# A change to a kernel

A Trainium2 kernel in raw Bass. Each change is traced through the code before it is run; then its result is given, and at the end why.

## The inputs

From the reference program:

~~~python
D_MODEL = 1024
BATCH = 1
SEQ = 512
DEPTH = 2
CTX_LEN = 256
GRID_W = 64
N_EVEN = (DEPTH + 1) // 2
N_ODD = DEPTH // 2
EPS = 1e-6
D_FOURIER = D_MODEL // 2
N_FOURIER_GROUPS = 4
FOURIER_GROUP_DIM = D_FOURIER // N_FOURIER_GROUPS
D_HYENA = D_MODEL // 2
HYENA_EMB_DIM = 33
HYENA_BANDS = (HYENA_EMB_DIM - 1) // 2
HYENA_FILTER_WIDTH = 64
HYENA_TARGET = 1e-2
HYENA_FAST_DECAY_PCT = 0.3
HYENA_SLOW_DECAY_PCT = 1.5
HYENA_MIN_DECAY = math.log(HYENA_TARGET) / HYENA_FAST_DECAY_PCT
HYENA_MAX_DECAY = math.log(HYENA_TARGET) / HYENA_SLOW_DECAY_PCT
MLA_HEADS = 16
Q_LORA_RANK = 256
KV_LORA_RANK = 128
QK_NOPE_DIM = 64
QK_ROPE_DIM = 32
V_HEAD_DIM = 64
QK_HEAD_DIM = QK_NOPE_DIM + QK_ROPE_DIM
ROPE_THETA = 10000.0
Q_BLOCK = 128
D_FF = 2816
N_MEM = 256
DA_HEADS = 4
DA_HEAD_DIM = 64
DA_V_DIM = 2 * DA_HEAD_DIM
DA_WIDTH = DA_HEADS * DA_V_DIM
HG_HEADS = 4
HG_DK = 128
HG_DV = 128
HG_WIDTH = HG_HEADS * HG_DV
HG_CHUNK = 64
HG_MIN_FORGET = 1e-20
MX_HEADS = 4
CONV_W = 3
def setup_inputs(seed=0):
    out = dict(first_inputs(seed))
    for name, value in second_inputs(seed + 1).items():
        if name != "x":
            out[name + "_2"] = value
    return out
def setup_inputs(seed=0):
    import zlib
    import numpy as np
    out = dict(_drawn_inputs(seed))
    spreads = {}
    factors = {'ctx': 3.252,
     'norm1': 7.996,
     'norm2': 33.733,
     'b_mod': 3.244,
     'ffn_conv_b': 64.0,
     'hy_conv_b': 8.0,
     'hy_filt_b1': 8.0,
     'hy_filt_b2': 8.0,
     'hy_filt_b3': 8.0,
     'hy_freq': 8.0,
     'mla_q_a_norm': 63.108,
     'mla_kv_a_norm': 64.0,
     'mla_q_norm': 58.258,
     'mla_k_norm': 64.0,
     'da_lambda_2': 3.129,
     'da_norm_g_2': 33.149,
     'hg_lb_fwd_2': 8.0,
     'hg_lb_bwd_2': 8.0,
     'hg_norm_g_2': 29.293,
     'conv_b_2': 6.651,
     'mem_2': 4.727,
     'w_mem_kv_2': 4.661}
    for name, (base, spread) in spreads.items():
        noise = np.random.default_rng([zlib.crc32(name.encode()), seed]).standard_normal(out[name].shape)
        drawn = base * np.exp(spread * noise) if base else spread * noise
        out[name] = __import__('jax').numpy.asarray(drawn.astype(out[name].dtype))
    for name, factor in factors.items():
        out[name] = (out[name] * factor).astype(out[name].dtype)
    return out
~~~

## The kernel

This version passes the check below. Parts that the changes do not touch are left out, as marked.

~~~python
import math
from contextlib import ExitStack
from functools import partial
import numpy as np
import concourse.bass as bass
from concourse import mybir
ALU = mybir.AluOpType
ACT = mybir.ActivationFunctionType
AX = mybir.AxisListType.X
F32 = mybir.dt.float32
F32R = mybir.dt.float32r
I32 = mybir.dt.int32
U8 = mybir.dt.uint8
D = 1024
S = 512
# ... lines 16 to 18 left out
EPS = 1e-6
# ... lines 20 to 23 left out
SPLITS = 3
# ... lines 25 to 38 left out
ROWS = {"mla_q_norm": 0, "mla_k_norm": 96, "da_norm_g_2": 192, "hg_norm_g_2": 448, "da_lambda_2": 704}
NROW = 1216
class Steps:
# ... lines 42 to 44 left out
    def up(self, *key):
        self.n += 1
        if key:
            assert Steps.counted or key not in self.value, key
            self.value[key] = self.n
        return self.sem, 1
    def at(self, *key):
        if not Steps.counted:
            return self.sem, self.value.get(key, 0)
        return self.sem, self.value[key]
    def now(self):
        return self.sem, self.n
    def mark(self, *key):
        self.value[key] = self.n
# ... lines 59 to 67 left out
class Banks:
# ... lines 69 to 71 left out
    def start(self):
        self.turn, self.holder, self.kept = list(range(8)), [None] * 8, set()
        self.place, self.former = {}, {}
    def take(self, *key):
        b = next(x for x in self.turn if x not in self.kept)
        self.turn.remove(b)
# ... lines 78 to 83 stand in the diff
        self.empty[key] = (steps.sem, steps.n)
        return up
    def free(self, *key):
        before = self.former[key]
        if before is None:
            return None, 0
        return self.empty[before] if Steps.counted else (None, 0)
class Nothing:
    def __getattr__(self, name):
        return self
    def __call__(self, *args, **kw):
        return self
# ... lines 96 to 98 left out
    def wait_ge(self, sem, value):
        if value > self.met.get(id(sem), 0):
            self.met[id(sem)] = value
            self.e.wait_ge(sem, value)
# ... lines 103 to 107 left out
class VectorE(Engine):
    def __init__(self, e):
# ... lines 110 to 112 left out
        self.reciprocal, self.memset, self.copy_predicated = e.reciprocal, e.memset, e.copy_predicated
        self.tensor_tensor_scan = e.tensor_tensor_scan
class ScalarE(Engine):
    def __init__(self, e):
        super().__init__(e)
        self.copy, self.activation, self.mul = e.copy, e.activation, e.mul
# ... lines 119 to 122 left out
class Ring:
    def __init__(self, tile, sems):
        self.tile, self.sems, self.splits = tile, sems, []
        self.order, self.place, self.freed, self.beside = [], {}, {}, {}
# ... lines 127 to 134 left out
    def ask(self, upto):
        while self.asked < min(upto, len(self.splits)):
            src, n = self.splits[self.asked]
            self.place[self.asked] = self.raw(src, n)
            self.asked += 1
    def next(self):
        self.p += 1
        self.ask(self.p + SPLITS)
        return self.p - 1
    def here(self, name):
        at = self.beside.setdefault(self.n, [])
# ... lines 146 to 153 left out
        up = steps.up(*name)
# ... lines 155 to 160 left out
        self.key, self.units = key, units
        self.last, self.kt = units[-1][0], units[-1][2]
class Linear:
# ... lines 164 to 172 left out
    def rows(self, src, n0, n1, kt, per=8, k0=0, kind="n"):
# ... lines 174 to 178 left out
def last_of(gen):
    for _ in gen:
        pass
def program(nc, dr, out):
    ctx = ExitStack()
    with ctx:
# ... lines 185 to 188 left out
        X = sb("X", [128, 8, S])
        CX = sb("CX", [128, 8, SC])
        ringt = sb("ring", [128, SLOTS, SLOT])
        pv = sb("pv", [128, NP])
        rows = sb("rows", [128, NROW])
# ... lines 194 to 196 left out
        sm = sb("sm", [128, 320])
        ident = sb("ident", [128, 128])
        ones = sb("ones", [128, 128])
        masks = sb("masks", [128, 5 * 128], U8)
        T = sb("T", [128, NT, 512])
        WH = sb("WH", [128, SPLITS, SLOT], F32R)
        WL = sb("WL", [128, SPLITS, SLOT], F32R)
# ... lines 204 to 209 left out
        PS = [ctx.enter_context(nc.psum_tensor(f"ps{i}", [128, 512], F32)) for i in range(8)]
        bank = Banks()
# ... lines 212 to 217 left out
        hy, fw, mla, att, trn, da, mem, hg, st0 = (works[x] for x in ("hyena", "ffn", "mla", "att", "turn", "da", "mem",
                                                                     "hgrn", "start"))
        lds = {}
        for x in ("pv", "ident", "x", "cx", "rows", "masks", "pos", "invf", "z", "fw", "rope", "mem0", "mem1"):
            lds[x] = (sem(f"{x}_landed"), 16)
        def ps(*key):
            return PS[bank.place[key]]
# ... lines 225 to 297 left out
        def pair_pe(pe, L, ins, pair):
# ... lines 299 to 304 left out
            for k in range(pair[0].kt):
                c = slice(k * 128, k * 128 + 128)
                for g, streams, bs, p in opened:
                    high, low = WH[:, p % SPLITS, c], WL[:, p % SPLITS, c]
# ... lines 309 to 322 left out
        def linear_pe(pe, L, ins, beside=None, groups=None, front=0):
# ... lines 324 to 329 left out
            for g in groups[front:]:
                streams = ins(g)
                bs = [bank.take(L.name, g.key, i) for i in range(len(streams))]
                for p, k0, k1 in g.units:
                    assert ring.next() == p
                    pe.wait_ge(*split.g.at("low", p))
                    for k in range(k0, k1):
                        c = slice((k - k0) * 128, (k - k0) * 128 + 128)
                        high, low = WH[:, p % SPLITS, c], WL[:, p % SPLITS, c]
# ... lines 339 to 352 left out
        def token_pe(pe, L, g, ready, beside=None):
            bs = [bank.take(L.name, g.key, t) for t in range(4)]
            for p, k0, k1 in g.units:
                assert ring.next() == p
                pe.wait_ge(*split.g.at("low", p))
                for k in range(k0, k1):
                    c = slice((k - k0) * 512, (k - k0) * 512 + 512)
                    high, low = WH[:, p % SPLITS, c], WL[:, p % SPLITS, c]
# ... lines 361 to 407 left out
        def adaln_pe(pe, chunks):
            def turned(c):
                b = bank.take("mod_t", c)
                pe.wait_ge(*bank.free("mod_t", c))
                turned_pe(pe, c, b, 0)
            before = None
            pe.wait_ge(*mod.a.at("cond"))
            pe.wait_ge(*mod.v.at("pick"))
            for c in chunks:
                rows_pe(pe, c)
                if before is not None:
                    turned(before)
                before = c
                yield
            turned(before)
        def adaln_a(act, chunks):
            for c in chunks:
                row_a(act, c)
                yield
        def adaln_v(dve, chunks):
            before = None
            for c in chunks:
                if before is not None:
                    added_v(dve, ("mod_t", before), before, 1)
                before = c
                yield
            added_v(dve, ("mod_t", before), before, 1)
# ... lines 435 to 442 left out
        def some_a(act, c0, n, waits=()):
# ... lines 444 to 488 left out
                pool.tensor_copy(T[:, acc, 0:N], src).then_inc(*nm.g.up("add", name, k))
            else:
                pool.wait_ge(*nm.g.at("add", name, k - 1))
                pool.tensor_tensor(T[:, acc, 0:N], T[:, acc, 0:N], src, ALU.add).then_inc(*nm.g.up("add", name, k))
# ... lines 493 to 595 left out
        def spread_v(dve, q):
            mean = ps("mean", q.name)[:, :]
# ... lines 598 to 609 left out
            act.mul(T[:, 1, :], ps("mean", q.name)[:, :], 1.0 / D).then_inc(*nm.a.up("mean", q.name))
# ... lines 611 to 1027 left out
        def idft_a(act, s):
            L = LEN[s][0]
            act.wait_ge(*hy.v.at("rn"))
            for c in range(4):
                act.wait_ge(*hy.pe.at("idft", s, c))
                act.wait_ge(*hy.pe.at("dft", 1 + s, 3, 0))
                act.activation(last_tile(s, c).rearrange("p (t e) -> p e t", e=2),
                               ps("idft", s, c)[:, 0:L].rearrange("p (e t) -> p e t", e=2), ACT.Identity,
                               scale=rn[:, s, c:c + 1]).then_inc(*bank.emptied(("idft", s, c), hy.a, "last", s, c))
# ... lines 1037 to 1220 left out
        def ffn_v(dve, L, cw, val_conv, down_v):
            for g in L.groups:
# ... lines 1223 to 1244 left out
                for s in range(L.nst):
                    if val:
                        hi, lo = hidden(L, n, s)
                        dve.wait_ge(*fw.a.at("high", L.name, n, s))
# ... lines 1249 to 1286 left out
        kpe = buf(1792, 6, 32)
        qtok = buf(1984, 4, 384)
        ktok = buf(3520, 6, 384)
        PT = [T[:, 0:6, :], buf(12480, 6, 512)]
        tabs = buf(15552, 4, 32)
        QT = [buf(7360, 4, 512), buf(15680, 4, 512)]
        KT = [buf(9408, 4, 768), buf(17728, 4, 768)]
        VT = [buf(5824, 6, 256), CX[:, :, :].rearrange("p a b -> p (a b)")[:, 0:1536].rearrange("p (a b) -> p a b", a=6)]
        OT = buf(20800, 8, 512)
        Pb = [buf(24896, 768), buf(25664, 768), T[:, 6:8, :].rearrange("p a b -> p (a b)")[:, 0:768]]
        scr = buf(26432, 768)
        scr_rope = CX[:, :, :].rearrange("p a b -> p (a b)")[:, 1536:1792]
        rq, nrq = (sm[:, x:x + 32].rearrange("p (g i) -> p g i", g=2) for x in (0, 32))
        st = sm[:, 224:256]
        st2, meanq = sm[:, 160:184], sm[:, 256:272]
# ... lines 1302 to 1308 stand in the diff
                return parts_done("n2", sts, s)
            linear_pe(pe, L_a, lambda g: [(halves[s], (S, SC)[s], ready(s)) for s in range(1 + (g.key == 2))], front=2)
            r = ring.raw(dr["mla_w_kpe"], 256)
            pe.wait_ge(*ring.landed(r))
            bs = [bank.take("kpe", i) for i in range(2)]
            for i, (N, parts) in enumerate(((S, HX), (SC, HC))):
                pe.wait_ge(*bank.free("kpe", i))
# ... lines 1316 to 1321 left out
            m.then_inc(*ring.frees(r, mla.pe, "kpe rows"))
            b = bank.take("stat")
            pe.wait_ge(*bank.free("stat"))
# ... lines 1325 to 1330 left out
            m.then_inc(*mla.pe.up("stat"))
            b = bank.take("kpe_t")
            pe.wait_ge(*bank.free("kpe_t"))
            pe.wait_ge(*mla.a.at("kpe"))
            for t in range(6):
                m = pe.matmul(PS[b][:, t * 32:t * 32 + 32], KP[:, t * 128:t * 128 + 128], pick[:, :], True, True)
            m.then_inc(*mla.pe.up("kpe"))
        def low_rank_a(act):
            for g in L_a.groups:
# ... lines 1340 to 1342 left out
                for s in range(1 + (g.key == 2)):
                    N = (S, SC)[s]
                    o = ps(L_a.name, g.key, s)[:, 0:N]
                    dst = aq[:, g.key, :] if g.key < 2 else ckv[:, 0:512] if s == 0 else ckv[:, 512:768]
                    act.activation(sq[:, g.key + s, 0:N], o, ACT.Square).then_inc(*mla.a.up())
                    act.activation(dst, o, ACT.Identity, scale=gain).then_inc(*bank.emptied((L_a.name, g.key, s), mla.a))
                mla.a.mark("low")
            act.wait_ge(*mla.pe.at("kpe rows"))
            for i, N in enumerate((S, SC)):
# ... lines 1352 to 1371 stand in the diff
            rest_to(pool, g.last + 3)
        def inverse_root_v(dve, W, y, x, t, scale):
            dve.wait_ge(*W.v.now())
            dve.tensor_scalar(y.bitcast(I32), x.bitcast(I32), -0.5, GUESS - 0.5 * math.log2(scale) * 2.0 ** 23, ALU.mult,
                              ALU.add).then_inc(*W.v.up())
            for _ in range(3):
                dve.wait_ge(*W.v.now())
                dve.tensor_tensor(t, y, y, ALU.mult).then_inc(*W.v.up())
                dve.wait_ge(*W.v.now())
                dve.scalar_tensor_tensor(t, t, -0.5 * scale, x, ALU.mult, ALU.mult).then_inc(*W.v.up())
                dve.wait_ge(*W.v.now())
                dve.scalar_tensor_tensor(y, t, 1.5, y, ALU.add, ALU.mult).then_inc(*W.v.up())
            dve.wait_ge(*W.v.now())
        def head_norm_v(dve, W, name, x3, n, w, gain_row, scratch, stat, extra=1.0):
            s3 = scratch[:, 0:n * w].rearrange("p (a b) -> p a b", a=n)
            dve.wait_ge(*W.v.now())
            dve.tensor_tensor(s3, x3, x3, ALU.mult).then_inc(*W.v.up())
            dve.wait_ge(*W.v.now())
            dve.tensor_reduce(stat[:, 0:n], s3, AX, ALU.add).then_inc(*W.v.up())
            dve.wait_ge(*W.v.now())
            dve.tensor_scalar(stat[:, 0:n], stat[:, 0:n], 1.0 / w, EPS, ALU.mult, ALU.add).then_inc(
                *W.v.up("ms", *name))
            yield
            dve.wait_ge(*W.a.at("root", *name))
            dve.reciprocal(stat[:, 0:n], stat[:, 0:n]).then_inc(*W.v.up())
            if extra != 1.0:
                dve.wait_ge(*W.v.now())
                dve.tensor_scalar(stat[:, 0:n], stat[:, 0:n], extra, None, ALU.mult).then_inc(*W.v.up())
            dve.wait_ge(*W.v.now())
            dve.tensor_tensor(x3, x3, stat[:, 0:n].unsqueeze(2).to_broadcast([128, n, w]), ALU.mult).then_inc(*W.v.up())
            dve.wait_ge(*W.v.now())
            dve.tensor_tensor(x3, x3, gain_row.unsqueeze(1).to_broadcast([128, n, w]), ALU.mult).then_inc(
                *W.v.up("normed", *name))
        def head_norm_a(act, W, name, n, stat):
            act.wait_ge(*W.v.at("ms", *name))
            act.activation(stat[:, 0:n], stat[:, 0:n], ACT.Sqrt).then_inc(*W.a.up("root", *name))
        def rotate_v(dve, W, x1, x2, cos, sin, s1, s2):
            dve.wait_ge(*W.v.now())
            dve.tensor_tensor(s1, x1, sin, ALU.mult).then_inc(*W.v.up())
            dve.tensor_tensor(s2, x2, sin, ALU.mult).then_inc(*W.v.up())
            dve.wait_ge(*W.v.now())
            dve.tensor_tensor(x1, x1, cos, ALU.mult).then_inc(*W.v.up())
            dve.tensor_tensor(x2, x2, cos, ALU.mult).then_inc(*W.v.up())
# ... lines 1415 to 1427 stand in the diff
                    (ktok, range(4), lambda g: KT[g][0:96, h, 0:512]),
                    (ktok, range(4, 6), lambda g: KT[g][0:96, h, 512:768])]
# ... lines 1430 to 1437 stand in the diff
            pe.wait_ge(*ring.landed(r))
            for t in range(4):
                b = bank.take("q", n, t)
                pe.wait_ge(*bank.free("q", n, t))
                for k in range(2):
                    m = pe.matmul(PS[b][:, 0:384], aq[:, k, t * 128:t * 128 + 128],
                                  ring.ap(r)[:, k * 384:k * 384 + 384], k == 0, k == 1)
                if t == 3:
                    m.then_inc(*ring.frees(r, mla.pe, "q", n, t))
                else:
                    m.then_inc(*mla.pe.up("q", n, t))
                if t % 2:
                    yield
            r = ring.raw(dr["mla_w_ukv"][n], 512)
            pe.wait_ge(*ring.landed(r))
            for t in range(6):
                b = bank.take("kv", n, t)
                pe.wait_ge(*bank.free("kv", n, t))
                m = pe.matmul(PS[b][:, :], ckv[:, t * 128:t * 128 + 128], ring.ap(r), True, True)
                if t == 5:
                    m.then_inc(*ring.frees(r, mla.pe, "kv", n, t))
                else:
                    m.then_inc(*mla.pe.up("kv", n, t))
                if t % 2:
                    yield
            for _ in range(6):
                yield
            for h in range(4):
                for x, (src, ts, dst) in enumerate(turns(h)):
                    b = bank.take("turn", n, h, x)
                    pe.wait_ge(*bank.free("turn", n, h, x))
                    pe.wait_ge(*mla.v.at("heads", n))
                    for o, t in enumerate(ts):
                        m = pe.transpose(PS[b][0:96, o * 128:o * 128 + 128], src[:, t, h * 96:h * 96 + 96], ident[:, :])
                    m.then_inc(*mla.pe.up("turn", n, h, x))
                if h % 2:
                    yield
        def heads_evict(eng, copy, W, n, h, odd):
            for x, (src, ts, dst) in enumerate(turns(h)):
                if (3 * h + x) % 2 == odd:
                    eng.wait_ge(*mla.pe.at("turn", n, h, x))
                    copy(dst(n % 2), ps("turn", n, h, x)[0:96, 0:len(ts) * 128]).then_inc(
                        *bank.emptied(("turn", n, h, x), W))
        def heads_a(act, n):
            for t in range(4):
                act.wait_ge(*mla.pe.at("q", n, t))
                if n:
                    act.wait_ge(*mla.pe.at("turn", n - 1, 3, 2))
                act.copy(qtok[:, t, :], ps("q", n, t)[:, 0:384]).then_inc(*bank.emptied(("q", n, t), mla.a, "q", n, t))
                if t % 2:
# ... lines 1488 to 1494 stand in the diff
                act.activation(ktok[:, t, :].rearrange("p (h c) -> p h c", h=4)[:, :, 0:64], kv[:, :, 0:64], ACT.Identity,
                               scale=rkv[:, t:t + 1]).then_inc(*mla.a.up())
                act.activation(VT[n % 2][:, t, :].rearrange("p (h c) -> p h c", h=4), kv[:, :, 64:128], ACT.Identity,
                               scale=rkv[:, t:t + 1]).then_inc(*bank.emptied(("kv", n, t), mla.a, "kv", n, t))
                if t % 2:
                    yield
            for _ in range(6):
                yield
            for h in range(4):
                heads_evict(act, act.copy, mla.a, n, h, 1)
                if h % 2:
                    yield
# ... lines 1507 to 1517 stand in the diff
            for step in range(13):
# ... lines 1519 to 1545 stand in the diff
                *mla.v.up())
        def query_factors_v(dve, n):
            g = n % 2
            if n >= 2:
                dve.wait_ge(*att.a.at("exp", 16 * n - 17, 1))
                dve.wait_ge(*att.v.at("max", 16 * n - 17))
            inverse_root_v(dve, mla, rq[:, g, :], meanq, nrq[:, g, :], 96.0)
            dve.tensor_scalar(nrq[:, g, :], rq[:, g, :], -1.0, None, ALU.mult).then_inc(*mla.v.up())
# ... lines 1554 to 1568 stand in the diff
            mean_v(dve, n, 1)
            query_v(dve, n, 0)
            yield
            mean_v(dve, n, 2)
            query_v(dve, n, 1)
            yield
            mean_v(dve, n, 3)
            yield
# ... lines 1577 to 1591 stand in the diff
            for h in range(4):
                heads_evict(dve, dve.tensor_copy, mla.v, n, h, 0)
                if h % 2:
                    yield
# ... lines 1596 to 1625 stand in the diff
        def lat_exp_a(act, i):
            s8 = sums(i)
            act.wait_ge(*att.v.at("max", i))
# ... lines 1629 to 1637 stand in the diff
            dve.tensor_tensor(s8[:, 5:6], s8[:, 3:4], s8[:, 4:5], ALU.add).then_inc(*att.v.up())
            dve.wait_ge(*att.v.now())
            dve.reciprocal(s8[:, 5:6], s8[:, 5:6]).then_inc(*att.v.up("sum", i))
        def lat_scale_g(pool, i):
            pool.wait_ge(*att.v.at("sum", i))
            pool.wait_ge(*att.a.at("exp", i, 1))
            pool.tensor_tensor(Pb[i % 3], Pb[i % 3], sums(i)[:, 5:6].to_broadcast([128, 768]), ALU.mult).then_inc(
# ... lines 1645 to 1679 stand in the diff
                act.copy(mixed(q)[0], ps("lv", q)[:, :]).then_inc(*trn.a.up("o", q))
# ... lines 1681 to 1687 stand in the diff
            if k < 6:
                dve.tensor_tensor(mixed(k)[1], OT[:, k, :], mixed(k)[0], ALU.subtract).then_inc(*trn.v.up("o", k))
            else:
                dve.tensor_tensor(mixed(k)[1], ps("lv", k)[:, :], mixed(k)[0], ALU.subtract).then_inc(
                    *bank.emptied(("lv", k), trn.v, "o", k))
        def latent(heads, last_mod, scores, turn, values, high):
            for x, _ in enumerate(heads(0)):
                if x % 2 and x < 10:
# ... lines 1696 to 1740 stand in the diff
            some_pe(pe, 22, 2)
        def mla_out_a(act):
            for g in L_o.groups:
                cast_to(act, g.last + 2)
                residual_a(act, L_o, g, g.key, ["n3x"])
# ... lines 1746 to 1754 left out
        class Attention:
            def __init__(self, name, q, keys, vals, scale, o, wdt, P, PT, ready):
                self.name, self.q, self.keys, self.vals, self.scale, self.o = name, q, keys, vals, scale, o
                self.wdt, self.P, self.PT, self.ready = wdt, P, PT, ready
# ... lines 1759 to 1761 left out
        def scores_pe(pe, A, i):
            for j, kap in enumerate(A.keys(i)):
                b = bank.take("s", A.name, i, j)
                pe.wait_ge(*bank.free("s", A.name, i, j))
                for done in A.ready:
                    pe.wait_ge(*done)
                pe.matmul(PS[b][:, 0:kap.shape[1]], A.q(i), kap, True, True).then_inc(*att.pe.up("scores", A.name, i, j))
        def exp_v(dve, A, i):
            s8, n = A.stats(i), len(A.keys(i))
            for j, kap in enumerate(A.keys(i)):
                dve.wait_ge(*att.pe.at("scores", A.name, i, j))
                dve.tensor_reduce(s8[:, j:j + 1], ps("s", A.name, i, j)[:, 0:kap.shape[1]], AX, ALU.max).then_inc(
                    *att.v.up())
            dve.wait_ge(*att.v.now())
            if n == 2:
                dve.tensor_scalar(s8[:, 2:3], s8[:, 0:1], s8[:, 1:2], -A.scale, ALU.max, ALU.mult).then_inc(
                    *att.v.up("max", A.name, i))
            else:
                dve.tensor_scalar(s8[:, 2:3], s8[:, 0:1], -A.scale, None, ALU.mult).then_inc(
                    *att.v.up("max", A.name, i))
        def exp_a(act, A, i):
            s8, o = A.stats(i), 0
            act.wait_ge(*att.v.at("max", A.name, i))
            if i >= 2:
                act.wait_ge(*att.pe.at("turn", A.name, i - 2, 0 if A.nk <= 4 else 1))
            for j, kap in enumerate(A.keys(i)):
                n = kap.shape[1]
                act.activation(A.P[:, i % 2, o:o + n], ps("s", A.name, i, j)[:, 0:n], ACT.Exp, bias=s8[:, 2:3],
                               scale=A.scale, accum_out=s8[:, 3 + j:4 + j]).then_inc(
                    *bank.emptied(("s", A.name, i, j), att.a, "exp", A.name, i, j))
                o += n
        def turn_pe(pe, A, i):
            for x in range(0, A.nk, 4):
                b = bank.take("t", A.name, i, x // 4)
                pe.wait_ge(*bank.free("t", A.name, i, x // 4))
                pe.wait_ge(*att.a.at("exp", A.name, i, len(A.keys(i)) - 1))
                for j in range(x, min(A.nk, x + 4)):
                    m = pe.transpose(PS[b][:, (j - x) * 128:(j - x + 1) * 128], A.P[:, i % 2, j * 128:j * 128 + 128],
                                     ident[:, :])
# ... lines 1801 to 1825 left out
        def values_v(dve, A, i):
            s8, n = A.stats(i), len(A.keys(i))
# ... lines 1828 to 1853 left out
        MIXD, MIXX, MIXH = buf(20480, 4, 512), buf(22528, 4, 512), buf(24576, 4, 512)
# ... lines 1855 to 1889 left out
        def tok_v(dve, l):
            dve.wait_ge(*da.a.at("tok", l, 1, 3))
            cos = sm[:, 96:128].rearrange("p (a b) -> p a b", a=4).unsqueeze(2).to_broadcast([128, 4, 8, 8])
            sin = sm[:, 128:160].rearrange("p (a b) -> p a b", a=4).unsqueeze(2).to_broadcast([128, 4, 8, 8])
            s1 = scr2[:, 0:256].rearrange("p (a b c) -> p a b c", a=4, b=8)
            s2 = scr2[:, 256:512].rearrange("p (a b c) -> p a b c", a=4, b=8)
            for x_ in (qt, kt_):
                x4 = x_.rearrange("p t (h c) -> p t h c", h=8)
# ... lines 1898 to 1944 left out
        def da_v(dve, l, stage, i):
            s8 = st[:, (i % 4) * 8:(i % 4) * 8 + 8]
# ... lines 1947 to 1962 left out
        def da_a(act, l, stage, i):
            s8 = st[:, (i % 4) * 8:(i % 4) * 8 + 8]
            if stage == 1:
# ... lines 1966 to 1970 left out
                for d, Pc in ((0, P0), (1, P1)):
                    act.activation(Pc[:, i % 3, :], ps("ds", l, i, d)[:, :], ACT.Exp, bias=s8[:, 2 + d:3 + d], scale=0.125,
                                   accum_out=s8[:, 4 + d:5 + d]).then_inc(
# ... lines 1974 to 2074 left out
        def totals(half, slot, h, odd):
            step = 2048 // half
# ... lines 2077 to 2079 left out
        def other_halves(half, h, query):
            first, step = totals(half, 1 if query else 0, h, 1)
# ... lines 2082 to 2330 left out
        def finish_v(dve, l, h):
            g0 = ROWS["hg_norm_g_2"] + 128 * l
            x3 = MIXH[:, :, h * 128:h * 128 + 128]
# ... lines 2334 to 2708 left out
    arr["rows"] = _np.tile(_np.concatenate([a[n].reshape(-1) for n in ROWS])[None, :], (128, 1))
# ... lines 2710 to 2752 left out
~~~

## The check

Each version is built for the chip and then run in the instruction-level simulator with its race detector on. The run must end, and the outputs must be finite and agree with the reference within bounds. A version can fail by a data race, a semaphore race, a deadlock, NaN or inf, wrong values, a read of memory that it has not written, or a refusal by the build. The simulator fills memory that was never written with NaN and refuses most reads of bytes that still belong to an earlier tile.

## Change 1, to the kernel above

~~~diff
--- before.py
+++ after.py
@@ -78,6 +78,14 @@
         self.turn.append(b)
         self.former[key], self.holder[b] = self.holder[b], key
         self.place[key] = b
+        return b
+    def hold(self, *key):
+        b = next((x for x in self.kept if self.holder[x][0] == key[0]), None)
+        if b is None:
+            b = self.take(*key)
+            self.kept.add(b)
+            return b
+        self.former[key], self.holder[b], self.place[key] = self.holder[b], key, b
         return b
     def emptied(self, key, steps, *name):
         up = steps.up(*name)
@@ -1302,7 +1310,7 @@
         fk, scratch24 = sm[:, 272:296], sm[:, 296:320]
         SCALE = 96 ** -0.5
         sq, KP = buf(7360, 4, 512), buf(9408, 768)
-        epsq, rkv = sm[:, 200:204], sm[:, 204:210]
+        epsq, rkv, epsk, mkv = sm[:, 200:204], sm[:, 204:210], sm[:, 210:216], sm[:, 216:222]
         def low_rank_pe(pe):
             sts = mod_streams("n2", 1, 0, "norm1")
             def ready(s):
@@ -1352,20 +1360,29 @@
                 act.copy(KP[:, i * S:i * S + N], ps("kpe", i)[:, 0:N]).then_inc(*bank.emptied(("kpe", i), mla.a))
             mla.a.mark("kpe")
             cast_to(act, g.last + 3)
-            act.wait_ge(*mla.v.at("mean kv"))
-            act.activation(rkv, rkv, ACT.Sqrt).then_inc(*mla.a.up("root kv"))
         def low_rank_v(dve):
             dve.wait_ge(*mla.pe.at("stat"))
-            dve.tensor_scalar(rkv, ps("stat")[:, 4:10], 1.0 / 128, EPS, ALU.mult, ALU.add).then_inc(*mla.v.up("mean kv"))
+            dve.tensor_scalar(mkv, ps("stat")[:, 4:10], 1.0 / 128, EPS, ALU.mult, ALU.add).then_inc(*mla.v.up())
             dve.tensor_scalar(epsq, ps("stat")[:, 0:4], EPS / 256, EPS * EPS, ALU.mult, ALU.add).then_inc(
                 *bank.emptied(("stat",), mla.v))
+            inverse_root_v(dve, mla, rkv, mkv, scratch24[:, 0:6], 1.0)
+            mla.v.mark("small")
+            dve.wait_ge(*lds["rows"])
+            dve.tensor_tensor(rows[:, 0:64], rows[:, 0:64], rows[:, 96:160], ALU.mult).then_inc(*mla.v.up())
             dve.wait_ge(*mla.pe.at("kpe"))
             dve.tensor_copy(kpe, ps("kpe_t")[:, 0:192].rearrange("p (a b) -> p a b", a=6)).then_inc(
                 *bank.emptied(("kpe_t",), mla.v, "kpe"))
-            dve.wait_ge(*lds["rows"])
-            dve.tensor_tensor(rows[:, 0:64], rows[:, 0:64], rows[:, 96:160], ALU.mult).then_inc(*mla.v.up())
-            dve.wait_ge(*mla.a.at("root kv"))
-            dve.reciprocal(rkv, rkv).then_inc(*mla.v.up("small"))
+            dve.wait_ge(*mla.v.now())
+            squares = scr_rope[:, 0:192].rearrange("p (a b) -> p a b", a=6)
+            dve.tensor_tensor(squares, kpe, kpe, ALU.mult).then_inc(*mla.v.up())
+            dve.wait_ge(*mla.v.now())
+            dve.tensor_reduce(epsk, squares, AX, ALU.add).then_inc(*mla.v.up())
+            dve.tensor_tensor(kpe, kpe, rows[:, 160:192].unsqueeze(1).to_broadcast([128, 6, 32]), ALU.mult).then_inc(
+                *mla.v.up())
+            dve.wait_ge(*mla.v.now())
+            dve.tensor_scalar(epsk, epsk, 1.0 / 96, EPS, ALU.mult, ALU.add).then_inc(*mla.v.up())
+            dve.wait_ge(*lds["rope"])
+            rope_v(dve, kpe[:, 0:4, :].unsqueeze(2), 1, 0)
         def low_rank_g(pool):
             for g in L_a.groups:
                 rest_to(pool, g.last + 2)
@@ -1415,13 +1432,13 @@
             dve.wait_ge(*W.v.now())
             dve.tensor_tensor(x1, x1, s2, ALU.subtract).then_inc(*W.v.up())
             dve.tensor_tensor(x2, x2, s1, ALU.add).then_inc(*W.v.up())
-        def rope_v(dve, x4):
+        def rope_v(dve, x4, heads, at):
             for rc in range(2):
-                cos = tabs[:, :, rc * 8:rc * 8 + 8].unsqueeze(2).to_broadcast([128, 4, 4, 8])
-                sin = tabs[:, :, 16 + rc * 8:24 + rc * 8].unsqueeze(2).to_broadcast([128, 4, 4, 8])
-                o = 64 + rc * 16
-                s1 = scr_rope[:, 0:128].rearrange("p (a b c) -> p a b c", a=4, b=4)
-                s2 = scr_rope[:, 128:256].rearrange("p (a b c) -> p a b c", a=4, b=4)
+                cos = tabs[:, :, rc * 8:rc * 8 + 8].unsqueeze(2).to_broadcast([128, 4, heads, 8])
+                sin = tabs[:, :, 16 + rc * 8:24 + rc * 8].unsqueeze(2).to_broadcast([128, 4, heads, 8])
+                o = at + rc * 16
+                s1 = scr_rope[:, 0:32 * heads].rearrange("p (a b c) -> p a b c", a=4, b=heads)
+                s2 = scr_rope[:, 128:128 + 32 * heads].rearrange("p (a b c) -> p a b c", a=4, b=heads)
                 rotate_v(dve, mla, x4[:, :, :, o:o + 8], x4[:, :, :, o + 8:o + 16], cos, sin, s1, s2)
         def turns(h):
             return [(qtok, range(4), lambda g: QT[g][0:96, h, :]),
@@ -1430,8 +1447,11 @@
         def batch(x):
             if x < 2:
                 return qtok.rearrange("p t (h c) -> p (t h) c", h=4)[:, 8 * x:8 * x + 8, :]
-            return ktok.rearrange("p t (h c) -> p (t h) c", h=4)[:, 8 * x - 16:8 * x - 8, :]
-        scrs = [x.rearrange("p (a b) -> p a b", a=8) for x in (scr, OT[:, 6:8, :].rearrange("p a b -> p (a b)")[:, 0:768])]
+            return ktok.rearrange("p t (h c) -> p (t h) c", h=4)[:, 8 * x - 16:8 * x - 8, 0:64]
+        def squares_of(x):
+            w = 96 if x < 2 else 64
+            s = scr if x % 2 == 0 else OT[:, 6:8, :].rearrange("p a b -> p (a b)")
+            return s[:, 0:8 * w].rearrange("p (a b) -> p a b", a=8)
         def heads_pe(pe, n):
             pe.wait_ge(*mla.a.at("low"))
             r = ring.raw(dr["mla_w_uq"][n], 768)
@@ -1488,7 +1508,7 @@
                     yield
             act.wait_ge(*mla.v.at("small"))
             if n >= 2:
-                act.wait_ge(*att.pe.at("values", 2 * n - 3))
+                act.wait_ge(*att.pe.at("values", 4 * n - 5))
             for t in range(6):
                 act.wait_ge(*mla.pe.at("kv", n, t))
                 kv = ps("kv", n, t)[:, :].rearrange("p (h c) -> p h c", h=4)
@@ -1507,11 +1527,9 @@
             mla.a.mark("made", n)
         def square_g(pool, n, x):
             pool.wait_ge(*(mla.a.at("q", n, 2 * x + 1) if x < 2 else mla.a.at("kv", n, 2 * x - 3)))
-            if x >= 2:
-                pool.wait_ge(*mla.v.at("kpe", n))
             if n or x >= 2:
                 pool.wait_ge(*mla.v.at("mean", *((n, x - 2) if x >= 2 else (n - 1, 4 - x))))
-            pool.tensor_tensor(scrs[x % 2], batch(x), batch(x), ALU.mult).then_inc(*mla.g.up("square", n, x))
+            pool.tensor_tensor(squares_of(x), batch(x), batch(x), ALU.mult).then_inc(*mla.g.up("square", n, x))
         def mean_of(x):
             return meanq[:, 8 * x:8 * x + 8] if x < 2 else st2[:, 8 * x - 16:8 * x - 8]
         def heads_g(pool, n):
@@ -1519,27 +1537,17 @@
                 if 1 <= step < 6:
                     square_g(pool, n, step - 1)
                 yield
-        def kpe_v(dve, n):
-            dve.wait_ge(*mla.v.at("kpe"))
-            if n:
-                dve.wait_ge(*mla.pe.at("turn", n - 1, 3, 2))
-            for t in range(6):
-                dve.tensor_copy(ktok[:, t, :].rearrange("p (h c) -> p h c", h=4)[:, :, 64:96],
-                                kpe[:, t, :].unsqueeze(1).to_broadcast([128, 4, 32])).then_inc(*mla.v.up())
-            mla.v.mark("kpe", n)
         def mean_v(dve, n, x):
             dve.wait_ge(*mla.g.at("square", n, x))
             if n:
                 dve.wait_ge(*mla.v.at("heads", n - 1))
             f = mean_of(x)
-            dve.tensor_reduce(f, scrs[x % 2], AX, ALU.add).then_inc(*mla.v.up())
+            dve.tensor_reduce(f, squares_of(x), AX, ALU.add).then_inc(*mla.v.up())
             dve.wait_ge(*mla.v.now())
-            if x < 2:
-                by_tile = f.rearrange("p (t h) -> p t h", h=4)
-                e = epsq[:, 2 * x:2 * x + 2].unsqueeze(2).to_broadcast([128, 2, 4])
-                dve.scalar_tensor_tensor(by_tile, by_tile, 1.0 / 96, e, ALU.mult, ALU.add).then_inc(*mla.v.up("mean", n, x))
-            else:
-                dve.tensor_scalar(f, f, 1.0 / 96, EPS, ALU.mult, ALU.add).then_inc(*mla.v.up("mean", n, x))
+            by_tile = f.rearrange("p (t h) -> p t h", h=4)
+            e = epsq[:, 2 * x:2 * x + 2] if x < 2 else epsk[:, 2 * x - 4:2 * x - 2]
+            dve.scalar_tensor_tensor(by_tile, by_tile, 1.0 / 96, e.unsqueeze(2).to_broadcast([128, 2, 4]), ALU.mult,
+                                     ALU.add).then_inc(*mla.v.up("mean", n, x))
         def query_v(dve, n, x):
             dve.wait_ge(*mla.g.at("square", n, x))
             dve.tensor_tensor(batch(x), batch(x), rows[:, 0:96].unsqueeze(1).to_broadcast([128, 8, 96]), ALU.mult).then_inc(
@@ -1554,15 +1562,14 @@
         def key_factors_v(dve, n):
             inverse_root_v(dve, mla, fk, st2, scratch24, 1.0)
         def key_v(dve, n, x):
-            x3 = batch(x)
-            dve.tensor_tensor(x3, x3, fk[:, 8 * x - 16:8 * x - 8].unsqueeze(2).to_broadcast([128, 8, 96]), ALU.mult).then_inc(
-                *mla.v.up())
-            dve.wait_ge(*mla.v.now())
-            dve.tensor_tensor(x3[:, :, 64:96], x3[:, :, 64:96], rows[:, 160:192].unsqueeze(1).to_broadcast([128, 8, 32]),
+            f, t = fk[:, 8 * x - 16:8 * x - 8], 2 * x - 4
+            dve.tensor_tensor(batch(x), batch(x), f.unsqueeze(2).to_broadcast([128, 8, 64]), ALU.mult).then_inc(*mla.v.up())
+            dve.tensor_tensor(ktok[:, t:t + 2, :].rearrange("p t (h c) -> p t h c", h=4)[:, :, :, 64:96],
+                              kpe[:, t:t + 2, :].unsqueeze(2).to_broadcast([128, 2, 4, 32]),
+                              f.rearrange("p (t h) -> p t h", h=4).unsqueeze(3).to_broadcast([128, 2, 4, 32]),
                               ALU.mult).then_inc(*mla.v.up())
         def heads_v(dve, n):
             yield
-            kpe_v(dve, n)
             yield
             mean_v(dve, n, 0)
             yield
@@ -1577,15 +1584,13 @@
             mean_v(dve, n, 4)
             key_factors_v(dve, n)
             yield
-            dve.wait_ge(*lds["rope"])
-            rope_v(dve, qtok.rearrange("p t (h c) -> p t h c", h=4))
             key_v(dve, n, 2)
+            key_v(dve, n, 3)
             yield
-            key_v(dve, n, 3)
             key_v(dve, n, 4)
+            query_factors_v(dve, n)
             yield
-            rope_v(dve, ktok[:, 0:4, :].rearrange("p t (h c) -> p t h c", h=4))
-            query_factors_v(dve, n)
+            rope_v(dve, qtok.rearrange("p t (h c) -> p t h c", h=4), 4, 64)
             mla.v.mark("heads", n)
             yield
             yield
@@ -1596,30 +1601,35 @@
             mla.v.mark("made", n)
         def item(i):
             n, j = divmod(i, 16)
-            return n, j // 4, j % 4
+            return n, j // 8 * 2 + j // 2 % 2, j // 4 % 2 * 2 + j % 2
         def sums(i):
             return st[:, (i % 4) * 8:(i % 4) * 8 + 8]
         def factor(of, i):
             n, h, t = item(i)
             return of[:, n % 2, 4 * t + h:4 * t + h + 1]
         CUTS = ((0, 512), (512, 768))
+        def scored(i, j):
+            return ps("lm", i)[:, 0:256] if j else ps("ls", i)[:, :]
+        def turned(i, x):
+            return ps("lm", i + 3)[:, 256:512] if x else ps("lt", i)[:, :]
         def lat_scores_pe(pe, i):
             n, h, t = item(i)
+            pe.wait_ge(*mla.v.at("made", n))
+            pe.wait_ge(*mla.a.at("made", n))
             for j, (c0, c1) in enumerate(CUTS):
-                b = bank.take("ls", i, j)
-                pe.wait_ge(*bank.free("ls", i, j))
-                pe.wait_ge(*mla.v.at("made", n))
-                pe.wait_ge(*mla.a.at("made", n))
-                pe.matmul(PS[b][:, 0:c1 - c0], QT[n % 2][0:96, h, t * 128:t * 128 + 128], KT[n % 2][0:96, h, c0:c1], True,
+                key = ("lm", i) if j else ("ls", i)
+                bank.take(*key)
+                pe.wait_ge(*bank.free(*key))
+                pe.matmul(scored(i, j), QT[n % 2][0:96, h, t * 128:t * 128 + 128], KT[n % 2][0:96, h, c0:c1], True,
                           True).then_inc(*att.pe.up("scores", i, j))
         def lat_max_v(dve, i):
             s8 = sums(i)
             if i >= 4:
                 dve.wait_ge(*att.g.at("scaled", i - 4))
                 dve.wait_ge(*att.a.at("exp", i - 4, 1))
-            for j, (c0, c1) in enumerate(CUTS):
+            for j in range(2):
                 dve.wait_ge(*att.pe.at("scores", i, j))
-                dve.tensor_reduce(s8[:, j:j + 1], ps("ls", i, j)[:, 0:c1 - c0], AX, ALU.max).then_inc(*att.v.up())
+                dve.tensor_reduce(s8[:, j:j + 1], scored(i, j), AX, ALU.max).then_inc(*att.v.up())
             dve.wait_ge(*att.v.now())
             dve.scalar_tensor_tensor(s8[:, 2:3], s8[:, 0:1], s8[:, 1:2], factor(nrq, i), ALU.max, ALU.mult).then_inc(
                 *att.v.up("max", i))
@@ -1629,9 +1639,9 @@
             if i >= 3:
                 act.wait_ge(*att.pe.at("turn", i - 3, 1))
             for j, (c0, c1) in enumerate(CUTS):
-                act.activation(Pb[i % 3][:, c0:c1], ps("ls", i, j)[:, 0:c1 - c0], ACT.Exp, bias=s8[:, 2:3],
-                               scale=factor(rq, i), accum_out=s8[:, 3 + j:4 + j]).then_inc(
-                    *bank.emptied(("ls", i, j), att.a, "exp", i, j))
+                act.activation(Pb[i % 3][:, c0:c1], scored(i, j), ACT.Exp, bias=s8[:, 2:3], scale=factor(rq, i),
+                               accum_out=s8[:, 3 + j:4 + j]).then_inc(
+                    *bank.emptied(("lm" if j else "ls", i), att.a, "exp", i, j))
         def lat_sum_v(dve, i):
             s8 = sums(i)
             dve.wait_ge(*att.a.at("exp", i, 1))
@@ -1645,35 +1655,52 @@
                 *att.g.up("scaled", i))
         def lat_turn_pe(pe, i):
             for x in range(2):
-                b = bank.take("lt", i, x)
-                pe.wait_ge(*bank.free("lt", i, x))
+                if x == 0:
+                    bank.take("lt", i)
+                    pe.wait_ge(*bank.free("lt", i))
+                elif i + 3 >= 64:
+                    bank.take("lm", i + 3)
+                    pe.wait_ge(*bank.free("lm", i + 3))
                 pe.wait_ge(*att.g.at("scaled", i))
-                for j in range(4 * x, 4 + 2 * x):
-                    m = pe.transpose(PS[b][:, (j - 4 * x) * 128:(j - 4 * x) * 128 + 128],
-                                     Pb[i % 3][:, j * 128:j * 128 + 128], ident[:, :])
+                for o, j in enumerate(range(4 * x, 4 + 2 * x)):
+                    m = pe.transpose(turned(i, x)[:, o * 128:o * 128 + 128], Pb[i % 3][:, j * 128:j * 128 + 128], ident[:, :])
                 m.then_inc(*att.pe.up("turn", i, x))
         def lat_turn_a(act, i):
             n, h, t = item(i)
             if i >= 8:
-                act.wait_ge(*att.pe.at("values", i // 8 - 1))
+                act.wait_ge(*att.pe.at("values", i // 4 - 2))
             for x in range(2):
                 act.wait_ge(*att.pe.at("turn", i, x))
                 k = 4 - 2 * x
-                act.copy(PT[h % 2][:, 4 * x:4 * x + k, t * 128:t * 128 + 128],
-                         ps("lt", i, x)[:, 0:128 * k].rearrange("p (a b) -> p a b", a=k)).then_inc(
-                    *bank.emptied(("lt", i, x), att.a, "turned", i, x))
-        def lat_values_pe(pe, q):
-            n, two = divmod(q, 2)
-            b = bank.take("lv", q)
-            pe.wait_ge(*bank.free("lv", q))
-            pe.wait_ge(*att.a.at("turned", 8 * q + 7, 1))
-            for j in range(6):
+                m = act.copy(PT[h % 2][:, 4 * x:4 * x + k, t * 128:t * 128 + 128],
+                             turned(i, x).rearrange("p (a b) -> p a b", a=k))
+                if x == 0:
+                    m.then_inc(*bank.emptied(("lt", i), att.a, "turned", i, x))
+                elif i + 3 >= 64:
+                    m.then_inc(*bank.emptied(("lm", i + 3), att.a, "turned", i, x))
+                else:
+                    m.then_inc(*att.a.up("turned", i, x))
+        def lat_values_pe(pe, v, part):
+            n, q = v // 4, v // 2
+            c0 = v % 2 * 256
+            if part == 0 and v % 2 == 0:
+                bank.hold("lv", q)
+                pe.wait_ge(*bank.free("lv", q))
+            if part == 0:
+                pe.wait_ge(*att.a.at("turned", 4 * v + 3, 1))
+            o = ps("lv", q)
+            for j in range(2 * part, 2 * part + 2):
                 for x in range(2):
-                    c = (2 * two + x) * 64
-                    m = pe.matmul(PS[b][64 * x:64 * x + 64, :], VT[n % 2][:, j, c:c + 64], PT[x][:, j, :], j == 0, j == 5)
-            m.then_inc(*att.pe.up("values", q))
-        def lat_values_a(act, q):
-            act.wait_ge(*att.pe.at("values", q))
+                    c = (q % 2 * 2 + x) * 64
+                    m = pe.matmul(o[64 * x:64 * x + 64, c0:c0 + 256], VT[n % 2][:, j, c:c + 64], PT[x][:, j, c0:c0 + 256],
+                                  j == 0, j == 5)
+            if part == 2:
+                m.then_inc(*att.pe.up("values", v))
+        def lat_values_a(act, v, part):
+            if part < 3 or v % 2 == 0:
+                return
+            q = v // 2
+            act.wait_ge(*att.pe.at("values", v))
             if q < 6:
                 act.copy(OT[:, q, :], ps("lv", q)[:, :]).then_inc(*bank.emptied(("lv", q), att.a, "values", q))
             else:
@@ -1681,7 +1708,7 @@
         def lat_high_a(act, k):
             act.wait_ge(*att.a.at("values", k))
             act.wait_ge(*mla.pe.at("turn", 3, 3, 2))
-            act.wait_ge(*att.pe.at("values", 5))
+            act.wait_ge(*att.pe.at("values", 11))
             act.copy(mixed(k)[0], OT[:, k, :]).then_inc(*trn.a.up("o", k))
         def lat_low_v(dve, k):
             dve.wait_ge(*trn.a.at("o", k))
@@ -1696,45 +1723,57 @@
                     next(last_mod, None)
             last_of(last_mod)
             beside = iter(())
-            for i in range(68):
-                if i < 64:
-                    if i % 16 == 0:
-                        last_of(beside)
-                        beside = heads(i // 16 + 1) if i < 48 else iter(())
-                    scores(i)
-                if i >= 10 and (i - 3) % 8 == 7:
-                    values((i - 3) // 8)
-                if 0 <= i - 2 < 64:
-                    turn(i - 2)
+            for i in range(71):
+                if i < 64 and i % 16 == 0:
+                    last_of(beside)
+                    beside = heads(i // 16 + 1) if i < 48 else iter(())
+                scores(i)
+                if 0 <= i - 3 < 64:
+                    turn(i - 3)
+                if i >= 7:
+                    values(*divmod(i - 7, 4))
                 if i % 16 >= 3:
                     next(beside, None)
-                if 54 <= i < 60:
-                    high(i - 54)
+                if 55 <= i < 62:
+                    high(i - 55)
         def latent_pe(pe):
-            latent(lambda n: heads_pe(pe, n), adaln_pe(pe, range(18, 22)), lambda i: lat_scores_pe(pe, i),
-                   lambda i: lat_turn_pe(pe, i), lambda q: lat_values_pe(pe, q), Nothing())
+            def scores(i):
+                if i < 64:
+                    lat_scores_pe(pe, i)
+            def values(v, part):
+                if v < 16 and part < 3:
+                    lat_values_pe(pe, v, part)
+            latent(lambda n: heads_pe(pe, n), adaln_pe(pe, range(18, 22)), scores, lambda i: lat_turn_pe(pe, i), values,
+                   Nothing())
+            bank.kept.clear()
         def latent_v(dve):
             def scores(i):
-                if i:
-                    lat_sum_v(dve, i - 1)
-                lat_max_v(dve, i)
-            def turn(i):
-                if i == 62:
-                    lat_sum_v(dve, 63)
-            def values(q):
-                if q >= 6:
-                    lat_low_v(dve, q)
-            latent(lambda n: heads_v(dve, n), adaln_v(dve, range(18, 22)), scores, turn, values,
-                   lambda k: lat_low_v(dve, k))
+                if 0 <= i - 2 < 64:
+                    lat_sum_v(dve, i - 2)
+                if i < 64:
+                    lat_max_v(dve, i)
+            def values(v, part):
+                if part == 3 and v in (13, 15):
+                    lat_low_v(dve, v // 2)
+            def high(k):
+                if k:
+                    lat_low_v(dve, k - 1)
+            latent(lambda n: heads_v(dve, n), adaln_v(dve, range(18, 22)), scores, Nothing(), values, high)
         def latent_a(act):
-            latent(lambda n: heads_a(act, n), adaln_a(act, range(18, 22)), lambda i: lat_exp_a(act, i),
-                   lambda i: lat_turn_a(act, i), lambda q: lat_values_a(act, q), lambda k: lat_high_a(act, k))
+            def scores(i):
+                if 0 <= i - 1 < 64:
+                    lat_exp_a(act, i - 1)
+            def high(k):
+                if k < 6:
+                    lat_high_a(act, k)
+            latent(lambda n: heads_a(act, n), adaln_a(act, range(18, 22)), scores, lambda i: lat_turn_a(act, i),
+                   lambda v, part: lat_values_a(act, v, part), high)
         def latent_g(pool):
             none_ = Nothing()
-            def turn(i):
-                if i == 62:
-                    lat_scale_g(pool, 63)
-            latent(lambda n: heads_g(pool, n), iter(()), lambda i: lat_scale_g(pool, i - 1) if i else None, turn, none_, none_)
+            def scores(i):
+                if 0 <= i - 2 < 64:
+                    lat_scale_g(pool, i - 2)
+            latent(lambda n: heads_g(pool, n), iter(()), scores, none_, none_, none_)
         def mla_out_pe(pe):
             linear_pe(pe, L_o, lambda g: [(mixed, S, lambda k: [trn.v.at("o", k)])], front=2)
             totals_pe(pe, ["n3x"])
~~~

### Trace

1. Hunks in order.
- `Banks.hold`: pins one of the eight PSUM banks in `kept` for every key with the same first word.
- Names `epsk` sm[210:216] and `mkv` sm[216:222]; `st` starts at 224.
- `low_rank_a`/`low_rank_v`: the root of `rkv` moves from ScalarE to VectorE; rope and gain are applied once to `kpe`; squares go in `scr_rope`.
- `rope_v(x4, heads, at)`; `batch` for keys narrows to 64 columns; `squares_of` replaces `scrs`.
- `heads_a`: wait on values index `4 * n - 5`.
- `square_g`, `kpe_v`, `mean_v`, `key_v`, `heads_v`: key part built from `kpe` times `fk`.
- `item` order; `scored`/`turned`: bank ("lm", i) shared by scores columns 0:256 and the turn of i-3 in columns 256:512.
- `lat_turn_*`, `lat_values_*`: values in halves, parts 0..2, in the held "lv" bank.
- `latent` loop of 71 trips: exp one trip late, sum/scale two late, turn three late.

2. New sm columns and the root. `mkv` is written by `dve.tensor_scalar(mkv, ps("stat")[:, 4:10]...)`; `inverse_root_v` begins with `dve.wait_ge(*W.v.now())`, so `mkv` and `epsq` are complete. Scratch is `scratch24[:, 0:6]`. The removed wait on "root kv" goes with the removed Sqrt. `mla.v.mark("small")` follows the closing wait inside `inverse_root_v`; its n covers the last write of `rkv`. Columns 200..222 stay below 224. This part holds.

3. `kpe`. Copy, then `dve.wait_ge(*mla.v.now())`, squares, wait, reduce to `epsk`. The gain multiply follows without a wait, but it reads `kpe` and writes `kpe`, and `squares` was complete at that wait, so no hazard. The next wait precedes the `epsk` scale, `rope_v` rotates tiles 0..3 with heads = 1, and `rotate_v` opens with a wait. Shapes: x4 [128,4,1,32], s1 32 elements, s2 from 128. `rows[:, 160:192]` is the key gain, awaited through lds["rows"]. The norm is taken before the rotation, as rotation keeps it; the gain precedes rope as before.

4. `key_v` writes ktok columns 64:96 as `kpe` times the factor, [128,2,4,32] on all three operands. Is ktok free? ScalarE's ktok write and its guard stand in `heads_a`. `kpe_v` used to wait for `mla.pe.at("turn", n - 1, 3, 2)`; `key_v` now runs after `mean_v(dve, n, 4)`, hence after the square of batch 4, hence after "kv" of PE in heads n, which follows the turns of n-1 in PE order (matmuls complete in program order per the Trainium skill's TensorE page). That closes it.

5. Items: n, then h = j//8*2 + j//2%2, t = j//4%2*2 + j%2. For j = 0..3: (h0,t0),(h0,t1),(h1,t0),(h1,t1); for j = 4..7 t is 2,3. So v covers one head pair and one half of 256 columns; `c0 = v % 2 * 256` agrees. `turn_a` for i = 8 waits values(0): same PT columns, v = 2 against v = 0. Consistent.

6. Bank "lm". At trip 3 PE writes scores(3,1) into lm(3)[0:256] and then transposes turn(0,1) into lm(3)[256:512]. The transposes wait only on `att.g.at("scaled", 0)`. VectorE's `lat_max_v(3)` reads lm(3)[0:256] after `scores(3,1)`. Does anything order that read against the transposes? scaled(0) follows sum(0), issued in VectorE's trip 2, before max(3). Nothing orders them. The Trainium skill's PSUM page says two engines on one bank and quadrant collide even at disjoint columns. The bytes do not overlap, so whether this is reported depends on the check's overlap rule and on timing. A possible B, kept open.

7. Bank rotation with exp late. `take` picks the oldest bank not in `kept`. From trip 7 "lv" is held (`part == 0 and v % 2 == 0`), leaving seven banks. Each trip takes ls(i), lm(i), lt(i-3): three. What does `beside` take in the same trip?

PE `heads_pe` yields: 2 (q), 3 (kv), 6 empty, 2 (turns). Calls run at i % 16 = 3..15, thirteen of them. Calls 1-2 are q, 3-5 kv, 6-11 empty, call 12 at i = 14 the turns of h = 0 and 1, since `if h % 2: yield` gives six banks in one call.

Call 12, i = 14, seven banks b0..b6: ls(14)=b0, lm(14)=b1, lt(11)=b2. Turns index 0..3 take b3..b6. Index 4 (h=1, x=1) takes b0, whose former holder is ("ls",14); index 5 (h=1, x=2) takes b1, former ("lm",14). values(1, 3) takes nothing on PE.

8. When is ("ls",14) emptied? By `bank.emptied(("lm" if j else "ls", i), ...)` in `lat_exp_a(14)`. ScalarE's `scores(i)` is `lat_exp_a(act, i - 1)`, so exp(14) stands in trip 15. ScalarE's trip 14 is exp(13), turn_a(11), the copy of lv(0), then `beside`. `heads_a` has the same yields (2, 3, 6, 2), so its call 12 runs `heads_evict(act, ..., h, 1)` for h = 0, 1: indices 1, 3 and 5 (`(3 * h + x) % 2 == odd`). Index 5 waits `mla.pe.at("turn", 1, 1, 2)`.

So PE at index 4 waits `bank.free`, that is exp(14,0). ScalarE, in queue order, waits for PE's index 5 before it reaches exp(14). Neither moves. VectorE also stops at index 4's evict.

9. Can something break the ring? The `met` filter skips only counts already waited for; exp(14,0) is a later count on `att.a` than anything yet incremented, as ScalarE increments in order. VectorE cannot empty ls: only exp does. Even with eight free banks index 5 would land on b0, with the same ring. Before the change exp(i) stood in trip i ahead of `beside`, so the same six turns found their banks released; the delay by one trip is what closes the ring. The heads(0) turns run before the loop and are unaffected.

10. Remaining places. lv(7)'s former is lv(6), emptied by `lat_low_v(6)` at trip 62; PE needs it at trip 63: fine. `turned` for i = 61..63 takes its own lm(64..66), emptied by ScalarE's copy: fine. `PS` accumulation: the odd half's start comes after the even half has ended in the same bank, so clearing bits does no harm.

11. Ranking. The ring at trip 14 holds on every schedule, being fixed by the issue orders and the bank rotation. The shared "lm" bank is an unordered same-bank access reached earlier, but on disjoint columns and dependent on timing. The forecast is a deadlock between PE's bank wait and ScalarE's evict, with a reported bank conflict as the second possibility.

Verdict before the run: it deadlocks (chance of passing: 5 in 100).

### Result

The version failed with a data race.

~~~text
PsumBankConflict: PSUM bank conflict (core 0): PE WRITE(ps2) and the earlier DVE READ(ps2) both use PSUM bank 2, partitions 0-31, and nothing orders them: the earlier instruction is DVE instruction #735 and engine PE is only synchronized with DVE instructions through #728.
Prior Instruction I-19045 : DVE TensorReduce wait:S[att_matmuls]>=8 out=[dt.float32@sm_set+249:[[320, 128], [1, 1]]] in=[dt.float32@ps2_set:[[512, 128], [1, 256]]] op=AluOpType.max axis=AxisListType.X  update:S[att_vector]++1
Current Instruction I-6872 :  PE Matmult out=[dt.float32@ps2_set+256:[[512, 128], [1, 128]]] in=[dt.float32@ident_set:[[128, 128], [1, 128]], dt.float32@AR_49_set+25408:[[27200, 128], [1, 128]]] start_tensor_calc=True stop_tensor_calc=True is_transpose=True tile_size=(128, 128) tile_position=(0, 0) 
~~~

## Trying a fix

Step 6: PE I-6872 transposes into ps2 from column 256 while VectorE I-19045, the max reduce, reads columns 0:256. PE must wait for `max` of `i + 3`. Steps 7 to 9's ring remains behind it, so the six-bank call is split into three-bank calls on all three engines.

~~~diff
--- before.py
+++ after.py
@@ -1481,5 +1481,5 @@
                 if t % 2:
                     yield
-            for _ in range(6):
+            for _ in range(4):
                 yield
             for h in range(4):
@@ -1491,6 +1491,5 @@
                         m = pe.transpose(PS[b][0:96, o * 128:o * 128 + 128], src[:, t, h * 96:h * 96 + 96], ident[:, :])
                     m.then_inc(*mla.pe.up("turn", n, h, x))
-                if h % 2:
-                    yield
+                yield
         def heads_evict(eng, copy, W, n, h, odd):
             for x, (src, ts, dst) in enumerate(turns(h)):
@@ -1519,10 +1518,9 @@
                 if t % 2:
                     yield
-            for _ in range(6):
+            for _ in range(4):
                 yield
             for h in range(4):
                 heads_evict(act, act.copy, mla.a, n, h, 1)
-                if h % 2:
-                    yield
+                yield
             mla.a.mark("made", n)
         def square_g(pool, n, x):
@@ -1593,10 +1591,7 @@
             rope_v(dve, qtok.rearrange("p t (h c) -> p t h c", h=4), 4, 64)
             mla.v.mark("heads", n)
-            yield
-            yield
             for h in range(4):
                 heads_evict(dve, dve.tensor_copy, mla.v, n, h, 0)
-                if h % 2:
-                    yield
+                yield
             mla.v.mark("made", n)
         def item(i):
@@ -1662,4 +1657,6 @@
                     bank.take("lm", i + 3)
                     pe.wait_ge(*bank.free("lm", i + 3))
+                else:
+                    pe.wait_ge(*att.v.at("max", i + 3))
                 pe.wait_ge(*att.g.at("scaled", i))
                 for o, j in enumerate(range(4 * x, 4 + 2 * x)):
~~~

PE's wait orders the bank after VectorE's read; ScalarE's copy and later exp follow PE. VectorE reaches that max from scores issued earlier in the trip, so no ring forms. Turns now fill calls 10 to 13, three banks each; with three latent banks a trip takes six of seven, so none wraps onto its own scores. All generators keep thirteen yields. A buffer lifetime in left-out lines is the main remaining risk. Chance of passing: 77 in 100.

The patched version passed the check.

The run confirms that the patched version passes the check; it was not run on a chip. It cures the fault: the wait orders the shared bank, and one bank still serves both uses. `max` is counted by the scaling after the reduce, so the wait covers slightly more than the bank needs. The `yield` hunks were not run alone, so the ring was neither shown nor separately cured by a run.

## Why change 1 failed

The deciding rule, from the message and the Trainium skill's PSUM page: two engines on one bank and quadrant must be ordered, even on disjoint columns. Before the change, `bank.take("lt", i, x)` with its `bank.free` wait gave each turn its own bank, emptied by its former holder. On a chip, accesses that overlap in time raise `PSUM_COLLISION`, and the colliding read mostly returns wrong data; whether they meet was not run.

The trace in hindsight. Step 6 found the exact pair, then weakened it: "whether this is reported depends on the check's overlap rule and on timing". The detector asks for an ordering, and `scaled` for 0 reaches back only to `lat_sum_v(0)`, so the order is missing on every schedule.

Step 11 then put a ring at trip 14 above an access reached at trip 3, though the run stops at the first fault.

`lat_exp_a(3)` reads the same columns too, but it first waits on `att.pe.at("turn", 0, 1)`, so it is ordered after those transposes; VectorE's reduce is the read of those columns that was left unordered.

The ring of steps 7 to 9 agrees with a recount: 3 + 6 takes against seven unheld banks. It was not run. In the patched version a `yield` after each h gives 3 + 3 = 6 takes in such a trip, so no turn needs a bank taken in the same trip.

To carry over. When a change lets two uses share one PSUM bank in separate columns, check that any two engines' accesses to that bank in the same quadrant of 32 partitions are ordered, by a wait or a chain of waits, whichever columns they touch. Rank such a fault by the trip in which it is first reached.
